# A change to a kernel

A Trainium2 kernel in raw Bass. Each change is traced through the code before it is run; then its result is given, and at the end why.

## The inputs

From the reference program:

~~~python
D_MODEL = 1024
BATCH = 1
SEQ = 512
DEPTH = 1
HEAD_DIM = 64
A_HEADS = 8
A_WIDTH = A_HEADS * HEAD_DIM
DECAY_LORA = 64
ICLR_LORA = 64
GATE_LORA = 160
GN_EPS = 64e-5
B_HEADS = 8
B_WIDTH = B_HEADS * HEAD_DIM
MOBA_BLOCK = 256
MOBA_TOP_K = 3
MOBA_Q_CHUNK = 16
FFN_HIDDEN = ((8 * D_MODEL // 3 + 255) // 256) * 256
RMS_EPS = 1e-6
SHIFT_WIDTH = 3 * A_WIDTH + DECAY_LORA + ICLR_LORA + GATE_LORA
PROJ_WIDTH = SHIFT_WIDTH + 3 * B_WIDTH + 2 * D_MODEL
kernel_name = "hybrid_rwkv7_moba_gated_block"
_drawn_inputs = setup_inputs
def setup_inputs(seed: int = 0) -> dict:
    key = jax.random.key(seed)
    ks = jax.random.split(key, 22)
    L = DEPTH
    f32 = jnp.float32
    def nrm(k, shape, scale):
        return jax.random.normal(k, shape, f32) * scale
    return {
        "x": nrm(ks[0], (BATCH, SEQ, D_MODEL), 1.0),
        "norm_mix_g": 1.0 + nrm(ks[1], (L, D_MODEL), 0.02),
        "w_in": nrm(ks[2], (L, D_MODEL, PROJ_WIDTH), D_MODEL ** -0.5),
        "mu_shift": jax.random.uniform(ks[3], (L, SHIFT_WIDTH), f32),
        "w0": jax.random.uniform(ks[4], (L, A_WIDTH), f32, -6.0, 0.0),
        "w_decay_up": nrm(ks[5], (L, DECAY_LORA, A_WIDTH), 0.5 * DECAY_LORA ** -0.5),
        "a0": nrm(ks[6], (L, A_WIDTH), 0.5),
        "w_iclr_up": nrm(ks[7], (L, ICLR_LORA, A_WIDTH), ICLR_LORA ** -0.5),
        "w_gate_up": nrm(ks[8], (L, GATE_LORA, A_WIDTH), GATE_LORA ** -0.5),
        "k_k": 0.85 + nrm(ks[9], (L, A_WIDTH), 0.05),
        "k_a": 1.0 + nrm(ks[10], (L, A_WIDTH), 0.05),
        "r_k": nrm(ks[11], (L, A_HEADS, HEAD_DIM), 0.1),
        "ln_x_w": 1.0 + nrm(ks[12], (L, A_WIDTH), 0.02),
        "ln_x_b": nrm(ks[13], (L, A_WIDTH), 0.02),
        "w_up_a": nrm(ks[14], (L, A_WIDTH, D_MODEL), A_WIDTH ** -0.5),
        "w_up_b": nrm(ks[15], (L, B_WIDTH, D_MODEL), B_WIDTH ** -0.5),
        "w_o": nrm(ks[16], (L, D_MODEL, D_MODEL), D_MODEL ** -0.5),
        "norm_ffn_g": 1.0 + nrm(ks[17], (L, D_MODEL), 0.02),
        "w_ffn_in": nrm(ks[18], (L, D_MODEL, 2 * FFN_HIDDEN), D_MODEL ** -0.5),
        "w_ffn_out": nrm(ks[19], (L, FFN_HIDDEN, D_MODEL), FFN_HIDDEN ** -0.5),
        "norm_final_g": 1.0 + nrm(ks[20], (D_MODEL,), 0.02),
    }
def setup_inputs(seed=0):
    import zlib
    import numpy as np
    out = dict(_drawn_inputs(seed))
    spreads = {}
    factors = {'norm_mix_g': 3.801,
     'w_decay_up': 7.212,
     'k_k': 27.079,
     'k_a': 3.041,
     'ln_x_w': 61.998,
     'ln_x_b': 59.278,
     'norm_ffn_g': 11.659,
     'norm_final_g': 8.763}
    for name, (base, spread) in spreads.items():
        noise = np.random.default_rng([zlib.crc32(name.encode()), seed]).standard_normal(out[name].shape)
        drawn = base * np.exp(spread * noise) if base else spread * noise
        out[name] = __import__('jax').numpy.asarray(drawn.astype(out[name].dtype))
    for name, factor in factors.items():
        out[name] = (out[name] * factor).astype(out[name].dtype)
    return out
~~~

## The kernel

This version passes the check below. Parts that the changes do not touch are left out, as marked.

~~~python
from contextlib import ExitStack
import concourse.bass as bass
from concourse import mybir
F32 = mybir.dt.float32
F32R = mybir.dt.float32r
U32 = mybir.dt.uint32
ALU = mybir.AluOpType
ACT = mybir.ActivationFunctionType
AX = mybir.AxisListType
P = 128
D = 1024
T = 512
KD = D // P
TT = T // P
HD = 64
AW = 512
NP_ = AW // P
NH = AW // HD
# ... lines 19 to 26 left out
QB = 32
# ... lines 28 to 36 left out
U_VB = 15
# ... lines 38 to 44 left out
N_SHIFT = 15
# ... lines 46 to 51 left out
LEAD = 3
# ... lines 53 to 59 left out
def build(nc, x, norm_mix_g, w_in, mu_shift, w0, w_decay_up, a0, w_iclr_up, w_gate_up, k_k, k_a, r_k,
# ... lines 61 to 65 left out
    with ExitStack() as ctx:
        at = [(nc.sbuf_base + 31) // 32 * 32]
        def sb(name, shape, dt=F32):
            t = nc.alloc_sbuf_tensor_at(name, shape, dt, offset=at[0])
            n = 4
            for s in shape[1:]:
                n *= s
            at[0] += (n + 31) // 32 * 32
            assert at[0] <= nc.sbuf_usable_end, (name, at[0])
            return t
        def sem(name):
            return ctx.enter_context(nc.semaphore(name))
        PS = ctx.enter_context(nc.psum_tensor("PS", [P, 8, 512], F32))
        ident = sb("ident", [P, P])
        blk1 = sb("blk1", [P, P])
# ... lines 81 to 98 left out
        at[0] = base
        lmix = sb("lmix", [P, 3, 512])
        assert at[0] <= mixers
        at[0] = base
        stage = sb("stage", [P, 2, NP_, T])
        at[0] = mixers
# ... lines 105 to 109 left out
        at[0] = mixers
        MT_rb = sb("MT_rb", [P, NH, 2, P])
        LK_rk = sb("LK_rk", [P, NH, 2, P])
        v_at = at[0]
# ... lines 114 to 121 stand in the diff
        loraT = sb("loraT", [P, T])
        resets = sb("resets", [P, T])
        at[0] = lora_at
        V_tok = sb("V_tok", [P, AW])
        B_tok = sb("B_tok", [P, AW])
        K_tok = sb("K_tok", [P, AW])
        kkE_R = sb("kkE_R", [P, NP_, TT, 2, P])
        Bt = sb("Bt", [P, NP_, T])
        Kt = sb("Kt", [P, NP_, T])
        rk = sb("rk", [P, NP_, T])
# ... lines 132 to 137 left out
        at[0] = base
        sq = sb("sq", [P, NP_, T])
        kk = sb("kk", [P, NP_, T])
        at[0] = scratch
        sg = sb("sg", [P, NP_, T])
        X = sb("X", [P, NP_, T])
        at[0] = scratch
        Mfull = sb("Mfull", [P, NP_, 2, TT, P])
        inverse_at = at[0]
        at[0] = scratch
        Tc = sb("Tc", [P, NP_, 2, TT, QB])
        TTc = sb("TTc", [P, NP_, 2, TT, QB])
        U_sb = sb("U_sb", [P, NH, HD])
        TmT = sb("TmT", [P, NH, P])
        S_sb = sb("S_sb", [P, NP_, HD])
        S_tmp = sb("S_tmp", [P, NP_, HD])
        assert at[0] <= inverse_at
        at[0] = inverse_at
        Mb = sb("Mb", [P, QB, QB])
        Tb = sb("Tb", [P, QB, QB])
        outer = sb("outer", [P, QB * QB])
        at[0] = inverse_at
# ... lines 160 to 167 stand in the diff
        top = (nc.sbuf_usable_end - TT * AW * 4) // 32 * 32
        assert at[0] <= top, (at[0], top)
        at[0] = top
        V_b = sb("V_b", [P, TT, AW])
        at[0] = top
        aT = sb("aT", [P, NP_, T])
        at[0] = mixers
        obT_hi = sb("obT_hi", [P, NP_, T], F32R)
        obT_lo = sb("obT_lo", [P, NP_, T], F32R)
        mixed = at[0]
        qkT = sb("qkT", [P, 2 * NP_, T])
        dist = sb("dist", [P, T])
        alibi = sb("alibi", [P, 2, T])
        sc = sb("sc", [P, 2, T])
        Pr = sb("Pr", [P, 2, T])
        PT = sb("PT", [P, 2, TT, P])
        nmax = sb("nmax", [P, 2, TT])
        rsum = sb("rsum", [P, 2, TT])
        rrec = sb("rrec", [P, 2, TT])
        O_sb = sb("O_sb", [P, TT, P])
        obf = sb("obf", [P, T])
        at[0] = mixed
        mixT_hi = sb("mixT_hi", [P, KD, T], F32R)
        mixT_lo = sb("mixT_lo", [P, KD, T], F32R)
        gmul = sb("gmul", [P, 2, 2, T])
        msum = sb("msum", [P, 2, T])
        mix_end = at[0]
        at[0] = base
# ... lines 196 to 202 left out
        at[0] = mix_end
        gates = sb("gates", [P, KD, 2, T])
        assert at[0] <= top
        at[0] = base
        xn2 = sb("xn2", [P, TT, D])
        junk2 = sb("junk2", [P, D])
        at[0] = base
# ... lines 210 to 234 left out
        hlo_ready = sem("hlo_ready")
# ... lines 236 to 241 stand in the diff
        dve_order = sem("dve_order")
        kkf_sq = sem("kkf_sq")
        nrm2_mm = sem("nrm2_mm")
        nrm2_ready = sem("nrm2_ready")
        nrm_ready = sem("nrm_ready")
        rinv_ready = sem("rinv_ready")
        kk_ready = sem("kk_ready")
# ... lines 249 to 252 left out
        X_ready = sem("X_ready")
# ... lines 254 to 260 stand in the diff
        R_ready = sem("R_ready")
        rk_ready = sem("rk_ready")
        gg_ready = sem("gg_ready")
        m_mm = sem("m_mm")
        m_even_ready = sem("m_even_ready")
        m_odd_ready = sem("m_odd_ready")
        m_stored = sem("m_stored")
        m_loaded = sem("m_loaded")
        T_eye = sem("T_eye")
# ... lines 270 to 279 left out
        tok_ready = sem("tok_ready")
# ... lines 281 to 284 left out
        g_mm = sem("g_mm")
# ... lines 286 to 289 left out
        S_ready = sem("S_ready")
        bonus_mm = sem("bonus_mm")
        bonv_ready = sem("bonv_ready")
        gate_mm = sem("gate_mm")
        gate_ready = sem("gate_ready")
        y_mm = sem("y_mm")
        yc_ready = sem("yc_ready")
# ... lines 297 to 303 left out
        ya_ready = sem("ya_ready")
        yahi_ready = sem("yahi_ready")
        yalo_ready = sem("yalo_ready")
        vb_ready = sem("vb_ready")
        fill_ready = sem("fill_ready")
# ... lines 309 to 344 left out
        def pc(name, i=0, n=None):
            o, k = PC[name]
            return par[:, o + i:o + i + (k if n is None else n)]
# ... lines 348 to 353 left out
        def cols(bank, shape, **k):
            return PS[:, bank, :].rearrange(shape, **k)
# ... lines 356 to 366 left out
        def _(sp):
# ... lines 368 to 396 left out
            sp.dma_start(wupg[:], w_gate_up[0].rearrange("(h p) c -> p h c", p=GH)).then_inc(lora_w_loaded, 16)
            for j in range(1, 12):
                load_cols(U_RKV + j, U_RKV + j, w_in, RKV_TILE[j] * P)
            def load_vb(j):
                u = U_VB + j
                slot = start_unit(u, u)
                for h in range(2):
                    sp.dma_start(wraw[:, slot, 512 * h:512 * h + 512],
                                 w_in[(2 * j + h) * P:(2 * j + h + 1) * P, C_VB:C_VB + AW])\
                      .then_inc(w_loaded[slot], 16)
# ... lines 407 to 409 left out
            def store_qk(n):
# ... lines 411 to 418 stand in the diff
                sp.dma_start(m_dram[q].rearrange("c i j -> i c j"),
                             Mfull[QB * q:QB * q + QB, :, :, :, QB * q:QB * q + QB].rearrange("i a b c j -> i (a b c) j"))\
                  .then_inc(m_stored, 16)
# ... lines 422 to 428 stand in the diff
            sp.dma_start(t_dram.rearrange("q c i j -> (q c) (i j)"), Tb[:].rearrange("b i j -> b (i j)"))\
# ... lines 430 to 450 left out
            sp.wait_ge(bonv_ready, TT)
# ... lines 452 to 492 left out
        def _(pool):
            n = [0]
            def link(ins):
                n[0] += 1
                ins.then_inc(pool_order, 1)
                pool.wait_ge(pool_order, n[0])
# ... lines 499 to 512 left out
            link(pool.memset(m_si[:], 1.0))
# ... lines 514 to 519 stand in the diff
                return t.rearrange("p (a b) -> p a b", b=P)
            def exponents(p):
                pool.wait_ge(X_ready, p + 1)
                link(pool.tensor_tensor(by_chunk(X[:, p, :]), by_chunk(X[:, p, :]), wide(x63[:, p, :]), ALU.subtract))
                pool.tensor_tensor(sg[:, p, :], X[:, p, :], sg[:, p, :], ALU.subtract).then_inc(P_ready, 1)
            def keys(p):
                pool.wait_ge(kk_ready, p + 1)
# ... lines 527 to 535 stand in the diff
                pool.tensor_tensor(gg[:, p, 0:TT - 1], kkE_R[:, p, 0:TT - 1, 1, P - 1], gmid[:, p, 1:TT], ALU.mult)\
                    .then_inc(gg_ready, 1)
                pool.wait_ge(gg_ready, p + 1)
                pool.wait_ge(mixed_ready, U_RKV + NP_ + p + 1)
                pool.tensor_tensor(kkE_R[:, p, :, 1, :], by_chunk(rkvT[:, p, :]), kkE_R[:, p, :, 1, :], ALU.mult)\
                    .then_inc(R_ready, 1)
                pool.wait_ge(amix_ready, p + 1)
# ... lines 543 to 554 stand in the diff
            pool.memset(TmT[:], 0.0).then_inc(T_zeros, 1)
            pool.wait_ge(rk_ready, NP_)
            pool.memset(MT_rb[:, :, 1, :], 0.0)
            pool.memset(LK_rk[:], 0.0).then_inc(score_zeros, 1)
# ... lines 559 to 576 left out
            def after_y(c):
                pool.wait_ge(yc_ready, c + 1)
                if c:
                    pool.wait_ge(yalo_ready, c)
                pool.tensor_tensor(ysq, yc[:], yc[:], ALU.mult).then_inc(ysq_ready, 1)
            def after_y2(c):
                pool.wait_ge(yrstd_ready, c + 1)
                pool.tensor_tensor(yT[:].rearrange("p i (two d) -> p two i d", two=2),
                                   yc[:].rearrange("p (two i) d -> p two i d", two=2),
# ... lines 586 to 596 stand in the diff
                    after_y3(c - 1)
# ... lines 598 to 606 left out
            pool.tensor_scalar(alibi[:, 0, :], dist[:], 0.5, None, ALU.mult).then_inc(alibi_ready, 1)
            pool.tensor_scalar(alibi[:, 1, :], dist[:], 0.25, None, ALU.mult).then_inc(alibi_ready, 1)
# ... lines 609 to 618 left out
        def _(act):
            def split_hi(u, fourth):
# ... lines 621 to 626 left out
                act.activation(w_hi[:, fourth % NSPL, 0:n], wraw[:, s, 0:n], ACT.Copy).then_inc(w_hi_ready, 1)
# ... lines 628 to 667 left out
            def lora_inputs():
                act.wait_ge(mixed_ready, U_LORA + 3)
                act.activation(loraT[0:HD, :], lmix[0:HD, 0, :], ACT.Tanh)
                act.activation(loraT[HD:P, :], lmix[HD:P, 0, :], ACT.Copy).then_inc(lora_ready, 1)
                act.activation(gdT[:], lmix[0:GH, 1:3, :], ACT.Sigmoid).then_inc(lora_ready, 1)
# ... lines 673 to 679 left out
            def key_squares(p):
                act.wait_ge(mixed_ready, U_RKV + p + 1)
                act.activation(sq[:, p, :], rkvT[:, NP_ + p, :], ACT.Square, scale=pc("k_k", p, 1)).then_inc(kkf_sq, 1)
            def by_chunk(t):
                return t.rearrange("p (a b) -> p a b", b=P)
            def exps(p):
                if p == 0:
                    act.wait_ge(X_ready, NP_)
                    act.activation(gmid[:], x63[:], ACT.Exp, scale=-CDEC).then_inc(gmid_ready, 1)
                act.wait_ge(P_ready, p + 1)
                act.activation(kkE_R[:, p, :, 1, :], by_chunk(X[:, p, :]), ACT.Exp, scale=-CDEC)
                act.activation(Kt[:, p, :], X[:, p, :], ACT.Exp, scale=CDEC)
                act.activation(kkE_R[:, p, :, 0, :], by_chunk(sg[:, p, :]), ACT.Exp, scale=-CDEC).then_inc(E_ready, 1)
            def norms(p):
# ... lines 694 to 704 stand in the diff
                   .then_inc(m_even_ready, 1)
            def tokens(c):
                for i, (dst, bank) in enumerate(((V_tok, 2), (B_tok, 3), (K_tok, 0))):
# ... lines 708 to 711 left out
                    act.activation(dst[:], PS[:, bank, :], ACT.Copy).then_inc(tok_ready, 1)
            def join_32(c, half):
# ... lines 714 to 718 left out
                act.activation(TmT[lo, :, hi], PS[lo, 6 + half, 256:512].rearrange("p (h c) -> p h c", c=QB),
                               ACT.Copy).then_inc(T_ready, 1)
# ... lines 721 to 725 left out
            def minus_u(c):
                for half in range(2):
# ... lines 728 to 730 left out
                        act.wait_ge(y_mm, c)
# ... lines 732 to 742 stand in the diff
            def y_affine(c):
# ... lines 744 to 750 left out
            def ya_hi(c):
                act.wait_ge(ya_ready, c + 1)
# ... lines 753 to 755 left out
                act.activation(yaT_hi[:, :, c * P:(c + 1) * P], yT[:], ACT.Copy).then_inc(yahi_ready, 1)
            for u in range(N_SHIFT):
# ... lines 758 to 761 left out
                    key_squares(u - 4)
# ... lines 763 to 784 stand in the diff
                act.activation(V_b[:, t, :], PS[:, VB_BANK[t], :], ACT.Copy).then_inc(vb_ready, 1)
            def fill_out(n):
# ... lines 787 to 789 left out
                act.activation(stage[:, n % 2, :, T - P:T], cols(1 if n % 2 else 7, "p (a b) -> p a b", b=P), ACT.Copy,
                               scale=1.0 if n % 2 else -HD ** -0.5).then_inc(fill_ready, 1)
            for c in range(TT):
# ... lines 793 to 796 left out
                split_hi(U_QK + 2 * c + LEAD, U_QK + 2 * c + LEAD)
                join_32(c, 0)
                join_32(c, 1)
                join_64(c, 0)
# ... lines 801 to 807 stand in the diff
                fill_out(2 * c + 1)
                ystd(c)
            split_hi(U_GATE + LEAD - 1, U_GATE + LEAD - 1)
# ... lines 811 to 813 left out
            def probs(h, t):
# ... lines 815 to 819 left out
                act.activation(Pr[:, k % 2, 0:n], sc[:, k % 2, 0:n], ACT.Exp, bias=nmax[:, h % 2, t:t + 1],
                               scale=-1.0, accum_out=rsum[:, h % 2, t:t + 1]).then_inc(Pr_ready, 1)
# ... lines 822 to 828 left out
            def ob_hi(p):
                act.wait_ge(obf_ready, p + 1)
                act.activation(obT_hi[:, p, :], obf[:], ACT.Copy).then_inc(obhi_ready, 1)
# ... lines 832 to 843 left out
            def mix_hi(k):
                act.wait_ge(msum_ready, k + 1)
                act.activation(mixT_hi[:, k, :], msum[:, k % 2, :], ACT.Copy).then_inc(mixhi_ready, 1)
# ... lines 847 to 878 left out
            for n in range(1, KD, 2):
                m = Z_ORDER[n]
                act.wait_ge(z_mm_out, n + 1)
                act.activation(zT[:, m, :], PS[:, m, :], ACT.Copy).then_inc(zT_ready, 1)
# ... lines 883 to 887 left out
        def _(dve):
            n = [0]
            def link(ins):
                n[0] += 1
                ins.then_inc(dve_order, 1)
                dve.wait_ge(dve_order, n[0])
            def split_lo(u, fourth):
                s, q = fourth % NRAW, fourth % NSPL
                dve.wait_ge(w_hi_ready, u + 1)
                n = unit_width(u)
                dve.tensor_tensor(w_lo[:, q, 0:n], wraw[:, s, 0:n], w_hi[:, q, 0:n].bitcast(F32), ALU.subtract)\
                   .then_inc(w_lo_ready, 1)
            def mean_square(which, t):
# ... lines 901 to 903 left out
                dve.tensor_scalar(s, s, 1.0 / D, RMS_EPS, ALU.mult, ALU.add).then_inc(ms_ready, 1)
            def norm(src, dst, which, t, tile=None):
# ... lines 906 to 911 left out
                if dst is not None:
                    dve.tensor_scalar(dst[:, tile, :], src[:, tile, :], r, None, ALU.mult).then_inc(xn_ready, 1)
# ... lines 914 to 927 left out
            dve.tensor_scalar(omka[:], pc("k_a"), -1.0, 1.0, ALU.mult, ALU.add).then_inc(omka_ready, 1)
# ... lines 929 to 935 left out
            def shift(u):
# ... lines 937 to 946 left out
                dve.scalar_tensor_tensor(out=dst[:, 1:T], in0=PS[0:np_, shift_bank(u), 0:T - 1], scalar=mu,
                                         in1=dst[:, 1:T], op0=ALU.mult, op1=ALU.add).then_inc(mixed_ready, 1)
            def decay_sums(p):
                dve.wait_ge(sg_ready, p + 1)
                if p == 0:
                    dve.wait_ge(zeros_ready, 1)
                link(dve.tensor_tensor_scan(X[:, p, :], resets[:], sg[:, p, :], 0.0, ALU.mult, ALU.add))
                dve.tensor_copy(x63[:, p, :], X[:, p, :].rearrange("p (a b) -> p a b", b=P)[:, :, HD - 1])\
                   .then_inc(X_ready, 1)
            def key_norm(p):
                dve.wait_ge(nrm2_mm, p + 1)
                dve.tensor_scalar(sq[:, p, :], PS[:, p % 2, :], 1e-24, None, ALU.max).then_inc(nrm2_ready, 1)
            def key_unit(p):
                dve.wait_ge(nrm_ready, p + 1)
                dve.reciprocal(sq[:, p, :], sq[:, p, :]).then_inc(rinv_ready, 1)
# ... lines 962 to 976 stand in the diff
                link(dve.tensor_tensor(o, Mb[:, j + 1:QB, j:j + 1].to_broadcast([P, n, w]),
                                       Tb[:, j:j + 1, 0:w].to_broadcast([P, n, w]), ALU.mult))
                ins = dve.tensor_tensor(Tb[:, j + 1:QB, 0:w], Tb[:, j + 1:QB, 0:w], o, ALU.subtract)
                if j < QB - 2:
# ... lines 981 to 999 left out
            def minus_32(c, half):
                r = slice(HD * half + QB, HD * half + HD)
                dve.wait_ge(pr_mm, 4 * c + half + 1)
                dve.tensor_scalar(PR[r].rearrange("p a h c -> p (a h) c")[:, :, 0:QB],
                                  PS[r, 4 + half, 0:256].rearrange("p (h c) -> p h c", c=QB), -1.0, None,
                                  ALU.mult).then_inc(pr_ready, 1)
            def minus_64(c, half):
                dve.wait_ge(pr_mm, 4 * c + 2 + half + 1)
                dve.tensor_scalar(PR[HD:P, half, :, 0:HD],
                                  PS[HD:P, 4 + half, 0:256].rearrange("p (h d) -> p h d", d=HD), -1.0, None, ALU.mult)\
                   .then_inc(pr_ready, 1)
            def state_g(c):
                for half in range(2):
# ... lines 1013 to 1024 stand in the diff
                dve.wait_ge(gg_ready, NP_)
                if c:
                    link(dve.tensor_tensor(S_tmp[:], src, S_sb[:], ALU.add))
                    dve.wait_ge(y_mm, c + 1)
                    dve.tensor_tensor(S_sb[:], S_tmp[:], wide(gg[:, :, c], HD), ALU.mult).then_inc(S_ready, 1)
                else:
                    dve.tensor_tensor(S_sb[:], src, wide(gg[:, :, c], HD), ALU.mult).then_inc(S_ready, 1)
            def y_centre(c):
# ... lines 1033 to 1038 left out
                dve.scalar_tensor_tensor(out=yc[:].rearrange("p (a b) d -> p a b d", a=2),
                                         in0=wide(ysum[:], HD).rearrange("p (a b) d -> p a b d", a=2),
                                         scalar=-1.0 / HD, in1=y.rearrange("p a (b d) -> p a b d", d=HD),
                                         op0=ALU.mult, op1=ALU.add).then_inc(yc_ready, 1)
            def y_var(c):
                dve.wait_ge(ysq_ready, c + 1)
                link(dve.tensor_reduce(yvar[:], ysq, AX.X, ALU.add))
                dve.tensor_scalar(yvar[:], yvar[:], 1.0 / HD, GN_EPS, ALU.mult, ALU.add).then_inc(yvar_ready, 1)
# ... lines 1047 to 1049 left out
            def ya_lo(c):
                cs = slice(c * P, (c + 1) * P)
                dve.wait_ge(yahi_ready, c + 1)
                dve.tensor_tensor(yaT_lo[:, :, cs], yT[:], yaT_hi[:, :, cs].bitcast(F32), ALU.subtract)\
# ... lines 1054 to 1087 stand in the diff
                if c == 0:
                    transposed()
                split_lo(U_QK + 2 * c + LEAD, U_QK + 2 * c + LEAD)
                minus_32(c, 0)
                minus_32(c, 1)
                minus_64(c, 0)
                minus_64(c, 1)
# ... lines 1095 to 1101 stand in the diff
                y_centre(c)
                y_var(c)
                y_rstd(c)
            split_lo(U_GATE + LEAD - 1, U_GATE + LEAD - 1)
            ya_lo(TT - 1)
            dve.memset(ss[:, 0, 0:1], 0.0).then_inc(gmul_ready, 2)
            def score_bias(h, t):
# ... lines 1109 to 1114 left out
                dve.tensor_tensor_reduce(sc[:, k % 2, 0:w], PS[:, 2 + k % 2, 0:w], alibi[:, h % 2, T - w:T],
                                         1.0, 3e38, ALU.add, ALU.min, nmax[:, h % 2, t:t + 1]).then_inc(sc_ready, 1)
            def attn_out(h):
# ... lines 1118 to 1123 left out
                dve.tensor_tensor(O_sb[:, :, HD * (h % 2):HD * (h % 2) + HD],
                                  PS[:, 6, 0:256].rearrange("p (t d) -> p t d", d=HD), wide(rrec[:, h % 2, :], HD),
                                  ALU.mult).then_inc(O_ready, 1)
# ... lines 1127 to 1169 left out
            for n, t in enumerate(WO_ORDER):
# ... lines 1171 to 1174 left out
                dve.tensor_tensor(x2[:, t, :].rearrange("p (a b) -> p a b", a=2),
                                  x2[:, t, :].rearrange("p (a b) -> p a b", a=2), PS[:, 2 * t:2 * t + 2, :],
                                  ALU.add).then_inc(x2_ready, 1)
# ... lines 1178 to 1210 left out
            def finish(t):
# ... lines 1212 to 1215 left out
                dve.scalar_tensor_tensor(out=fin[:, t, :], in0=x3[:, t, :], scalar=rstd[:, 2, t:t + 1],
                                         in1=gfin[:], op0=ALU.mult, op1=ALU.mult).then_inc(fin_ready, 1)
            for t in range(TT):
                dve.wait_ge(z_T, t + 1)
                dve.tensor_tensor(x3[:, t, :].rearrange("p (a b) -> p a b", a=2),
                                  x2[:, t, :].rearrange("p (a b) -> p a b", a=2), PS[:, 2 * t:2 * t + 2, :],
                                  ALU.add).then_inc(x3_ready, 1)
# ... lines 1223 to 1226 left out
        def _(pe):
# ... lines 1228 to 1268 left out
            def key_norm(p):
                pe.wait_ge(kkf_sq, p + 1)
                if p >= 2:
                    pe.wait_ge(nrm2_ready, p - 1)
# ... lines 1273 to 1279 stand in the diff
                else:
                    pe.wait_ge(sg_ready, NP_)
                    pe.wait_ge(a_ready, NP_)
                for c in range(TT):
                    for odd in range(2):
                        r = slice(HD * odd, HD * odd + HD)
                        ins = pe.matmul(PS[:, b + odd, c * P:(c + 1) * P], kkE_R[r, p, c, 0, :],
                                        Bt[r, p, c * P:(c + 1) * P], start=True, stop=True)
                        if c == TT - 1:
                            ins.then_inc(m_mm, 1)
            def scores(c):
                cs = slice(c * P, (c + 1) * P)
                def bank_free(q):
# ... lines 1293 to 1304 stand in the diff
                    bank_free(q)
# ... lines 1306 to 1317 left out
            def tokens(c):
                cs = slice(c * P, (c + 1) * P)
# ... lines 1320 to 1325 left out
            def products_32(c, half):
                lo, hi = slice(HD * half, HD * half + QB), slice(HD * half + QB, HD * half + HD)
                if half == 0:
                    pe.wait_ge(score_ready, 8 * c + 4)
                    if c == 0:
# ... lines 1331 to 1337 stand in the diff
                    pe.wait_ge(G_ready, 2 * (c - 1) + half + 1)
                for h in range(NH):
                    ins = pe.matmul(PS[hi, 4 + half, QB * h:QB * h + QB], MT_rb[lo, h, 0, hi], Tc[lo, h % 4, h // 4, c, :],
# ... lines 1341 to 1349 left out
            def merge_32(c, half):
# ... lines 1351 to 1354 left out
                else:
                    pe.wait_ge(m_odd_ready, NP_)
                if half:
                    pe.wait_ge(fill_ready, 2 * c + 1)
# ... lines 1359 to 1387 left out
            def solve(c):
                pe.wait_ge(tok_ready, 3 * c + 3)
                pe.wait_ge(score_ready, 8 * c + 8)
                if c:
# ... lines 1392 to 1414 stand in the diff
                    pe.wait_ge(T_ready, 4 * (c + 1))
# ... lines 1416 to 1420 left out
            def state(c):
                pe.wait_ge(U_ready, 2 * c + 2)
                for h in range(NH):
# ... lines 1424 to 1426 left out
                    pe.matmul(o, K_tok[:, hc], V_tok[:, hc], start=True, stop=False)
                    ins = pe.matmul(o, B_tok[:, hc], U_sb[:, 4 * (h % 2) + h // 2, :], start=False, stop=True)
                ins.then_inc(s_mm, 1)
# ... lines 1430 to 1446 stand in the diff
                if c + 1 < TT:
                    pe.wait_ge(score_ready, 8 * (c + 1) + 8)
# ... lines 1449 to 1452 left out
            for u in range(N_SHIFT):
                take(u)
                if u >= 3:
                    pe.wait_ge(mixed_ready, u - 1)
                project(u, u, shift_bank(u), GH if u in (U_LORA + 1, U_LORA + 2) else P, fresh=0 if u == 0 else None)\
                    .then_inc(w_used, 1)
                if u in (3, 4):
                    lora(2 * (u - 3))
# ... lines 1461 to 1469 stand in the diff
                take(u)
                if j == 0:
                    pe.wait_ge(nrm2_ready, NP_)
                    pe.wait_ge(mixed_ready, N_SHIFT - 1)
                    pe.wait_ge(m_even_ready, NP_)
                    pe.wait_ge(m_odd_ready, NP_)
                for kk_ in range(2):
                    k = 2 * j + kk_
                    w = slice(512 * kk_, 512 * kk_ + 512)
                    for t in range(TT):
                        ts = slice(t * P, (t + 1) * P)
# ... lines 1481 to 1486 stand in the diff
                    pe.wait_ge(vb_ready, TT)
# ... lines 1488 to 1511 left out
            def attn_scores(k):
# ... lines 1513 to 1518 left out
                else:
                    pe.wait_ge(vb_ready, TT)
                    pe.wait_ge(bonv_ready, TT)
                    pe.wait_ge(gate_ready, TT)
                pe.matmul(PS[:, 2 + k % 2, 0:P * (t + 1)], qkT[r, h - h % 2, t * P:(t + 1) * P],
                          qkT[r, h - h % 2 + 1, 0:P * (t + 1)], start=True, stop=True).then_inc(s_done, 1)
# ... lines 1525 to 1548 left out
            def gate(k):
# ... lines 1550 to 1552 left out
                if k % 2 == 0:
# ... lines 1554 to 1558 left out
                    else:
                        pe.wait_ge(vb_ready, 1)
# ... lines 1561 to 1664 left out
~~~

## The check

Each version is built for the chip and then run in the instruction-level simulator with its race detector on. The run must end, and the outputs must be finite and agree with the reference within bounds. A version can fail by a data race, a semaphore race, a deadlock, NaN or inf, wrong values, a read of memory that it has not written, or a refusal by the build. The simulator fills memory that was never written with NaN and refuses most reads of bytes that still belong to an earlier tile.

## Change 1, to the kernel above

~~~diff
--- before.py
+++ after.py
@@ -114,8 +114,13 @@
         at[0] = mixers
         rkvT = sb("rkvT", [P, 12, T])
         assert mixers + 8 * T * 4 == v_at
+        gate_at = at[0]
         wupg = sb("wupg", [GH, 2, AW])
         gdT = sb("gdT", [GH, 2, T])
+        gates_end = at[0]
+        at[0] = gate_at
+        gT = sb("gT", [P, NP_, T])
+        assert at[0] == gates_end
         m_si = sb("m_si", [P, 2, P])
         lora_at = at[0]
         wupda = sb("wupda", [P, AW])
@@ -160,8 +165,6 @@
         PR = sb("PR", [P, 2, 4, P])
         G_sb = PR[:, 0].rearrange("p h (two d) -> p (h two) d", two=2)
         Tm = sb("Tm", [P, NH, HD])
-        bonv = sb("bonv", [P, NP_, P])
-        gsb = sb("gsb", [P, NP_, P])
         yc = sb("yc", [P, NH, HD])
         yT = sb("yT", [P, NP_, P])
         ysq = yT[:].rearrange("p a (b d) -> p (a b) d", d=HD)
@@ -236,6 +239,7 @@
         tm_ready = sem("tm_ready")
         mixed_ready = sem("mixed_ready")
         omu_ready = sem("omu_ready")
+        r_scaled = sem("r_scaled")
         lora_ready = sem("lora_ready")
         zeros_ready = sem("zeros_ready")
         pool_order = sem("pool_order")
@@ -254,7 +258,8 @@
         gmid_ready = sem("gmid_ready")
         P_ready = sem("P_ready")
         E_ready = sem("E_ready")
-        B_kkE_ready = sem("B_kkE_ready")
+        B_ready = sem("B_ready")
+        kkE_ready = sem("kkE_ready")
         amix_ready = sem("amix_ready")
         kp_ready = sem("kp_ready")
         Kt_ready = sem("Kt_ready")
@@ -411,8 +416,7 @@
                 sp.wait_ge(fill_ready, n + 1)
                 sp.dma_start(qk_dram[n].rearrange("p (a b) -> p a b", a=NP_), stage[:, n % 2, :, T - P:T])\
                   .then_inc(qk_stored[n % 2], 16)
-            for j in range(3):
-                load_vb(j)
+            load_vb(0)
             sp.wait_ge(m_even_ready, NP_)
             sp.wait_ge(m_odd_ready, NP_)
             for q in range(NQ):
@@ -422,7 +426,8 @@
             sp.wait_ge(m_stored, 16 * NQ)
             sp.dma_start(Mb[:].rearrange("b i j -> b (i j)"), m_dram.rearrange("q c i j -> (q c) (i j)"))\
               .then_inc(m_loaded, 16)
-            load_vb(3)
+            for j in range(1, 4):
+                load_vb(j)
             for n in range(3):
                 load_qk(n)
             sp.wait_ge(T_done, 1)
@@ -514,6 +519,8 @@
             for i in range(2):
                 link(pool.affine_select(out=m_si[:, i, :], in_=m_si[:, i, :], compare_op=ALU.is_ge, fill=0.0,
                                         base=i - 1, pattern=[[1, P]], channel_multiplier=-1))
+            link(pool.memset(Tb[:], 0.0))
+            pool.memset(Tb[:].rearrange("b i j -> b (i j)")[:, 0:QB * QB:QB + 1], 1.0).then_inc(T_eye, 1)
             link(pool.memset(resets[:], 1.0))
             pool.memset(resets[:].rearrange("p (a b) -> p a b", b=P)[:, :, 0:1], 0.0).then_inc(zeros_ready, 1)
             def by_chunk(t):
@@ -527,9 +534,7 @@
                 pool.wait_ge(a_ready, p + 1)
                 link(pool.tensor_tensor(Bt[:, p, :], kk[:, p, :], aT[:, p, :], ALU.mult))
                 pool.wait_ge(E_ready, p + 1)
-                pool.tensor_tensor(Bt[:, p, :], Bt[:, p, :], Kt[:, p, :], ALU.mult)
-                pool.tensor_tensor(kkE_R[:, p, :, 0, :], by_chunk(kk[:, p, :]), kkE_R[:, p, :, 0, :], ALU.mult)\
-                    .then_inc(B_kkE_ready, 1)
+                pool.tensor_tensor(Bt[:, p, :], Bt[:, p, :], Kt[:, p, :], ALU.mult).then_inc(B_ready, 1)
             def rows(p):
                 if p == 0:
                     pool.wait_ge(gmid_ready, 1)
@@ -543,12 +548,13 @@
                 pool.tensor_tensor(rk[:, p, :], aT[:, p, :], rkvT[:, NP_ + p, :], ALU.mult).then_inc(kp_ready, 1)
                 pool.wait_ge(kp_ready, p + 1)
                 pool.tensor_tensor(Kt[:, p, :], rk[:, p, :], Kt[:, p, :], ALU.mult).then_inc(Kt_ready, 1)
+                pool.wait_ge(Kt_ready, p + 1)
+                pool.wait_ge(r_scaled, p + 1)
+                pool.tensor_tensor(rk[:, p, :], rk[:, p, :], rkvT[:, p, :], ALU.mult).then_inc(rk_ready, 1)
             for p in range(NP_):
                 exponents(p)
             for p in range(NP_):
                 keys(p)
-            link(pool.memset(Tb[:], 0.0))
-            pool.memset(Tb[:].rearrange("b i j -> b (i j)")[:, 0:QB * QB:QB + 1], 1.0).then_inc(T_eye, 1)
             for p in range(NP_):
                 rows(p)
             pool.wait_ge(m_stored, 16 * NQ)
@@ -586,11 +592,13 @@
                                    wide(yvar[:], HD).rearrange("p (two i) d -> p two i d", two=2),
                                    ALU.mult).then_inc(yn_ready, 1)
             def after_y3(c):
+                cs = slice(c * P, (c + 1) * P)
                 pool.wait_ge(yT_ready, c + 1)
-                pool.wait_ge(bonv_ready, c + 1)
-                link(pool.tensor_tensor(yT[:], yT[:], bonv[:], ALU.add))
-                pool.wait_ge(gate_ready, c + 1)
-                pool.tensor_tensor(yT[:], yT[:], gsb[:], ALU.mult).then_inc(ya_ready, 1)
+                if c == 0:
+                    pool.wait_ge(bonv_ready, NP_)
+                    pool.wait_ge(gate_ready, NP_)
+                link(pool.tensor_tensor(yT[:], yT[:], rk[:, :, cs], ALU.add))
+                pool.tensor_tensor(yT[:], yT[:], gT[:, :, cs], ALU.mult).then_inc(ya_ready, 1)
             for c in range(TT):
                 place_T(c)
                 if c:
@@ -694,11 +702,14 @@
                 act.wait_ge(nrm2_ready, p + 1)
                 act.activation(sq[:, p, :], sq[:, p, :], ACT.Sqrt).then_inc(nrm_ready, 1)
             def a_mix(p):
-                act.wait_ge(B_kkE_ready, p + 1)
+                act.wait_ge(B_ready, p + 1)
                 if p == 0:
                     act.wait_ge(omka_ready, 1)
                 act.activation(aT[:, p, :], aT[:, p, :], ACT.Identity, bias=omka[:, p:p + 1], scale=pc("k_a", p, 1))\
                    .then_inc(amix_ready, 1)
+            def row_scale(p):
+                act.wait_ge(R_ready, p + 1)
+                act.activation(rkvT[:, p, :], rkvT[:, p, :], ACT.Copy, scale=pc("r_k", p, 1)).then_inc(r_scaled, 1)
             def m_even(p):
                 act.wait_ge(m_mm, 2 * p + 1)
                 act.activation(Mfull[:, p, 0].rearrange("p c s -> p (c s)"), PS[:, 2 + 4 * (p % 2), :], ACT.Copy)\
@@ -732,11 +743,10 @@
                     act.activation(U_sb[:, 4 * half:4 * half + 4, :],
                                    PS[:, 6 + half, 0:256].rearrange("p (h d) -> p h d", d=HD), ACT.Copy,
                                    scale=-1.0).then_inc(U_ready, 1)
-            def gate_out(c):
-                act.wait_ge(gate_mm, c + 1)
-                if c:
-                    act.wait_ge(ya_ready, c)
-                act.activation(gsb[:].rearrange("p a b -> p (a b)"), PS[:, 3, :], ACT.Copy).then_inc(gate_ready, 1)
+            def gate_out(p):
+                if p == 0:
+                    act.wait_ge(gate_mm, 1)
+                act.activation(gT[:, p, :], PS[:, 1 + p, :], ACT.Copy).then_inc(gate_ready, 1)
             def ystd(c):
                 act.wait_ge(yvar_ready, c + 1)
                 act.activation(yvar[:], yvar[:], ACT.Sqrt).then_inc(ystd_ready, 1)
@@ -763,22 +773,28 @@
                 if u == 6:
                     norms(0)
                     norms(1)
-                if u == 9:
+                if u == 7:
+                    for p in range(NP_):
+                        exps(p)
+                if u == 8:
                     norms(2)
                     norms(3)
+                if u in (10, 12):
+                    for p in range(u - 10, u - 8):
+                        m_even(p)
+                        a_mix(p)
+                if u >= 13:
+                    for p in range(2 * (u - 13), 2 * (u - 13) + 2):
+                        row_scale(p)
                 keep_part(u)
                 if u in (3, 4):
                     sigmoids(2 * (u - 3))
                     sigmoids(2 * (u - 3) + 1)
-                if u in (7, 8):
-                    exps(2 * (u - 7))
-                    exps(2 * (u - 7) + 1)
-                if u in (11, 13):
-                    for p in range(u - 11, u - 9):
-                        m_even(p)
-                        a_mix(p)
             for j in range(4):
                 split_hi(U_VB + j + LEAD, U_VB + j + LEAD)
+                if j == 1:
+                    for p in range(NP_):
+                        gate_out(p)
             act.wait_ge(w_used, U_VB + 4)
             act.wait_ge(kp_ready, NP_)
             for t in range(TT):
@@ -801,7 +817,6 @@
                 join_64(c, 1)
                 if c:
                     ya_hi(c - 1)
-                gate_out(c)
                 minus_u(c)
                 if c + 1 < TT:
                     split_hi(U_QK + 2 * c + 1 + LEAD, U_QK + 2 * c + 1 + LEAD)
@@ -962,15 +977,17 @@
                 dve.wait_ge(rinv_ready, p + 1)
                 dve.scalar_tensor_tensor(out=kk[:, p, :], in0=rkvT[:, NP_ + p, :], scalar=pc("k_k", p, 1),
                                          in1=sq[:, p, :], op0=ALU.mult, op1=ALU.mult).then_inc(kk_ready, 1)
+            def key_rows(p):
+                dve.wait_ge(kk_ready, p + 1)
+                dve.wait_ge(E_ready, p + 1)
+                e = kkE_R[:, p, :, 0, :]
+                dve.tensor_tensor(e, kk[:, p, :].rearrange("p (a b) -> p a b", b=P), e, ALU.mult).then_inc(kkE_ready, 1)
             def m_odd(p):
                 dve.wait_ge(m_mm, 2 * p + 2)
+                if p == 0:
+                    dve.wait_ge(E_ready, NP_)
                 dve.tensor_copy(Mfull[:, p, 1].rearrange("p c s -> p (c s)"), PS[:, 3 + 4 * (p % 2), :])\
                    .then_inc(m_odd_ready, 1)
-            def row_bonus(p):
-                dve.wait_ge(kp_ready, p + 1)
-                dve.wait_ge(Kt_ready, p + 1)
-                dve.scalar_tensor_tensor(out=rk[:, p, :], in0=rkvT[:, p, :], scalar=pc("r_k", p, 1),
-                                         in1=rk[:, p, :], op0=ALU.mult, op1=ALU.mult).then_inc(rk_ready, 1)
             def eliminate(j):
                 n, w = QB - 1 - j, j + 1
                 o = outer[:, 0:n * w].rearrange("b (i c) -> b i c", c=w)
@@ -1013,12 +1030,9 @@
                     dve.wait_ge(g_mm, 2 * c + half + 1)
                     dve.tensor_copy(G_sb[:, 4 * half:4 * half + 4, :],
                                     PS[:, 4 + half, 0:256].rearrange("p (h d) -> p h d", d=HD)).then_inc(G_ready, 1)
-            def bonus(c):
-                dve.wait_ge(bonus_mm, c + 1)
-                if c:
-                    dve.wait_ge(ya_ready, c)
-                dve.tensor_tensor(bonv[:], cols(2, "p (a b) -> p a b", b=P), rkvT[:, 8:12, c * P:(c + 1) * P],
-                                  ALU.mult).then_inc(bonv_ready, 1)
+            def bonus(p):
+                dve.wait_ge(bonus_mm, p + 1)
+                dve.tensor_tensor(rk[:, p, :], PS[:, 1 + p, :], rkvT[:, 8 + p, :], ALU.mult).then_inc(bonv_ready, 1)
             def state(c):
                 src = PS[:, 0, 0:256].rearrange("p (a d) -> p a d", d=HD)
                 dve.wait_ge(s_mm, c + 1)
@@ -1054,34 +1068,38 @@
                    .then_inc(yalo_ready, 1)
             for u in range(N_SHIFT):
                 split_lo(u + LEAD, u + LEAD)
+                if u in (4, 5):
+                    decay_sums(2 * (u - 4))
+                    decay_sums(2 * (u - 4) + 1)
                 if u == 6:
                     key_norm(0)
                     key_norm(1)
                     key_unit(0)
-                if u == 9:
+                if u == 7:
+                    key_unit(1)
+                    key_rows(0)
+                    key_rows(1)
+                if u == 8:
                     key_norm(2)
                     key_norm(3)
+                    key_unit(2)
+                if u == 9:
+                    key_unit(3)
+                    key_rows(2)
+                    key_rows(3)
+                if u in (10, 12):
+                    m_odd(u - 10)
+                    m_odd(u - 9)
                 shift(u)
-                if u in (4, 5):
-                    decay_sums(2 * (u - 4))
-                    decay_sums(2 * (u - 4) + 1)
-                if u == 7:
-                    key_unit(1)
-                if u == 9:
-                    key_unit(2)
-                if u == 10:
-                    key_unit(3)
-                if u in (11, 13):
-                    m_odd(u - 11)
-                    m_odd(u - 10)
             dve.wait_ge(m_loaded, 16)
             dve.wait_ge(T_eye, 1)
             for j in range(QB - 1):
-                if j % 8 == 0:
-                    split_lo(U_VB + j // 8 + LEAD, U_VB + j // 8 + LEAD)
+                if j in (0, 9, 17, 24):
+                    late = (0, 9, 17, 24).index(j)
+                    split_lo(U_VB + late + LEAD, U_VB + late + LEAD)
                 eliminate(j)
             for p in range(NP_):
-                row_bonus(p)
+                bonus(p)
             for c in range(TT):
                 more = c + 1 < TT
                 scores(c)
@@ -1095,7 +1113,6 @@
                 if c:
                     ya_lo(c - 1)
                 state_g(c)
-                bonus(c)
                 if more:
                     split_lo(U_QK + 2 * c + 1 + LEAD, U_QK + 2 * c + 1 + LEAD)
                     state(c)
@@ -1273,7 +1290,8 @@
                 pe.matmul(PS[:, p % 2, :], blk1[:], sq[:, p, :], start=True, stop=True).then_inc(nrm2_mm, 1)
             def key_products(p):
                 b = 2 + 4 * (p % 2)
-                pe.wait_ge(B_kkE_ready, p + 1)
+                pe.wait_ge(B_ready, p + 1)
+                pe.wait_ge(kkE_ready, p + 1)
                 if p >= 2:
                     pe.wait_ge(m_even_ready, p - 1)
                     pe.wait_ge(m_odd_ready, p - 1)
@@ -1293,12 +1311,11 @@
                     if q >= 4:
                         pe.wait_ge(score_ready, 8 * c + q - 3)
                     elif c:
-                        pe.wait_ge(*((S_ready, c), (yc_ready, c), (bonv_ready, c), (gate_ready, c))[q])
+                        pe.wait_ge(*((S_ready, c), (yc_ready, c), (tok_ready, 3 * c), (tok_ready, 3 * c))[q])
                     else:
-                        pe.wait_ge(*((vb_ready, 1), (nrm2_ready, NP_), (m_even_ready, NP_), (m_odd_ready, NP_))[q])
+                        pe.wait_ge(*((vb_ready, 1), (bonv_ready, 1), (bonv_ready, 2), (bonv_ready, 3))[q])
                 fill(c, 0, 0, 2)
                 if c == 0:
-                    pe.wait_ge(B_kkE_ready, NP_)
                     pe.wait_ge(R_ready, NP_)
                     pe.wait_ge(Kt_ready, NP_)
                 for q in range(0, 8, 2):
@@ -1331,7 +1348,7 @@
                         pe.wait_ge(t_loaded, 16 * NQ)
                         pe.wait_ge(TTc_ready, 1)
                         pe.wait_ge(vb_ready, TT)
-                        pe.wait_ge(mixed_ready, N_SHIFT)
+                        pe.wait_ge(bonv_ready, NP_)
                     else:
                         pe.wait_ge(yc_ready, c)
                 if c:
@@ -1392,23 +1409,20 @@
                     pe.wait_ge(S_ready, c)
                 pe.wait_ge(pr_ready, 4 * (c + 1))
                 for odd in range(2):
-                    r = slice(HD * odd, HD * odd + HD)
                     for i in range(4):
                         h = 2 * i + odd
-                        o = PS[:, 4 + odd, i * HD:(i + 1) * HD]
-                        ins = pe.matmul(o, LK_rk[:, 4 * odd + i, 0, :], V_tok[:, h * HD:(h + 1) * HD], start=True,
-                                        stop=c == 0)
-                        if c:
-                            ins = pe.matmul(o, kkE_R[r, i, c, 0, :], S_sb[r, i, :], start=False, stop=True)
-                    ins.then_inc(g_mm, 1)
-                pe.wait_ge(rk_ready, NP_)
-                pe.matmul(cols(2, "p (a b) -> p a b", b=P), blk1[:], rk[:, :, c * P:(c + 1) * P], start=True, stop=True)\
-                  .then_inc(bonus_mm, 1)
-                for p in range(NP_):
-                    for k in range(2):
-                        ins = pe.matmul(PS[:, 3, p * P:(p + 1) * P], wupg[:, k, p * P:(p + 1) * P],
-                                        gdT[:, k, c * P:(c + 1) * P], start=k == 0, stop=k == 1)
-                ins.then_inc(gate_mm, 1)
+                        ins = pe.matmul(PS[:, 4 + odd, i * HD:(i + 1) * HD], LK_rk[:, 4 * odd + i, 0, :],
+                                        V_tok[:, h * HD:(h + 1) * HD], start=i == 0 or c == 0, stop=c == 0)
+                    if c == 0:
+                        ins.then_inc(g_mm, 1)
+                if c:
+                    for i in range(4):
+                        for odd in range(2):
+                            r = slice(HD * odd, HD * odd + HD)
+                            ins = pe.matmul(PS[:, 4 + odd, i * HD:(i + 1) * HD], kkE_R[r, i, c, 0, :], S_sb[r, i, :],
+                                            start=False, stop=i == 3)
+                            if i == 3:
+                                ins.then_inc(g_mm, 1)
                 fill(c, 1, 4, 1)
                 for half in range(2):
                     pe.wait_ge(G_ready, 2 * c + half + 1)
@@ -1430,17 +1444,19 @@
             def outputs(c):
                 pe.wait_ge(U_ready, 2 * c + 2)
                 pe.wait_ge(G_ready, 2 * c + 1)
+                pe.wait_ge(fill_ready, 2 * c + 2)
                 for odd, bank in ((1, 4), (0, 1)):
-                    if bank == 1:
-                        pe.wait_ge(fill_ready, 2 * c + 2)
-                    r = slice(HD * odd, HD * odd + HD)
                     for i in range(4):
                         h, sh = 2 * i + odd, 4 * odd + i
                         o = PS[:, bank, i * HD:(i + 1) * HD]
-                        pe.matmul(o, LK_rk[:, sh, 1, :], V_tok[:, h * HD:(h + 1) * HD], start=True, stop=False)
-                        ins = pe.matmul(o, MT_rb[:, sh, 1, :], U_sb[:, sh, :], start=False, stop=c == 0)
-                        if c:
-                            ins = pe.matmul(o, kkE_R[r, i, c, 1, :], S_sb[r, i, :], start=False, stop=True)
+                        pe.matmul(o, LK_rk[:, sh, 1, :], V_tok[:, h * HD:(h + 1) * HD], start=i == 0, stop=False)
+                        ins = pe.matmul(o, MT_rb[:, sh, 1, :], U_sb[:, sh, :], start=False, stop=c == 0 and i == 3)
+                if c:
+                    for i in range(4):
+                        for odd, bank in ((1, 4), (0, 1)):
+                            r = slice(HD * odd, HD * odd + HD)
+                            ins = pe.matmul(PS[:, bank, i * HD:(i + 1) * HD], kkE_R[r, i, c, 1, :], S_sb[r, i, :],
+                                            start=False, stop=i == 3)
                 ins.then_inc(y_mm, 1)
             def y_T(c):
                 pe.wait_ge(yn_ready, c + 1)
@@ -1461,9 +1477,20 @@
                     lora(2 * (u - 3) + 1)
                 if 4 <= u < 8:
                     key_norm(u - 4)
-                if u in (10, 12):
-                    key_products(u - 10)
+                if u in (9, 11):
                     key_products(u - 9)
+                    key_products(u - 8)
+            def gate_rows():
+                pe.wait_ge(mixed_ready, N_SHIFT)
+                for p in range(NP_):
+                    for k in range(2):
+                        ins = pe.matmul(PS[:, 1 + p, :], wupg[:, k, p * P:(p + 1) * P], gdT[:, k, :],
+                                        start=k == 0, stop=k == 1)
+                ins.then_inc(gate_mm, 1)
+            def bonus_rows(p):
+                pe.wait_ge(rk_ready, p + 1)
+                pe.wait_ge(gate_ready, p + 1)
+                pe.matmul(PS[:, 1 + p, :], blk1[:], rk[:, p, :], start=True, stop=True).then_inc(bonus_mm, 1)
             for j in range(4):
                 u = U_VB + j
                 q = u % NSPL
@@ -1481,6 +1508,11 @@
                         ins = three(PS[:, VB_BANK[t], :], hT_hi[:, k, ts], hT_lo[:, k, ts], w_hi[:, q, w], w_lo[:, q, w],
                                     k == 0, k == KD - 1)
                 ins.then_inc(w_used, 1)
+                if j == 0:
+                    gate_rows()
+                if j == 2:
+                    for p in range(NP_):
+                        bonus_rows(p)
             for c in range(TT):
                 more = c + 1 < TT
                 if c == 0:
~~~

### Trace

1. Hunks in order.
- SBUF: gT [P,4,512] is laid over wupg and gdT; bonv and gsb go away.
- Semaphores: r_scaled is new; B_kkE_ready splits into B_ready and kkE_ready.
- SP: one load_vb before the m_dram stores, three after.
- Pool: Tb is initialised early, keys(p) loses the kkE product, rows(p) gains the r·k product into rk, and after_y3 reads rk and gT for every chunk.
- ACT: a_mix waits on B_ready, row_scale is new, gate_out runs four times into gT from banks 1 to 4, exps/m_even/a_mix move.
- DVE: key_rows is new, row_bonus is gone, bonus(p) writes rk before the chunk loop.
- PE: new waits in key_products, scores and products_32; solve and outputs regroup accumulation; gate_rows and bonus_rows are new.

2. gT size. wupg holds 2·512·4 = 4096 bytes and gdT 4096; gT holds 4·512·4 = 8192, so the assert holds. Could gate_out overwrite operands of a running matmul? `act.wait_ge(gate_mm, 1)` follows an increment on the last of eight matmuls, and the Trainium skill's TensorE page says matmuls complete in program order. That closes it.

3. Banks for gate_rows. Bank 1 was freed by nrm2_ready, banks 2 and 3 by m_even_ready and m_odd_ready, all waited at j == 0, and bank 4 by `pe.wait_ge(mixed_ready, N_SHIFT)`. VB_BANK is not printed; the old waits (mixed_ready N_SHIFT-1 before VB, N_SHIFT before bank 4) fit a set without bank 4. bonus_rows(p) reuses bank 1+p after gate_ready p+1. scores(0) frees banks 1, 2, 3 by bonv_ready 1, 2, 3; products_32 frees bank 4 by bonv_ready 4.

4. Later chunks. Bank 2 at scores(1) waits tok_ready 3, and the previous users of banks 2 and 3 are tokens(0), evacuated by then. Scores' own copies are covered by score_ready in solve.

5. The key path. PE at u=9 needs B_ready 1, 2 and kkE_ready 1, 2; key_rows(0) and (1) run on DVE at u=7 after ACT's exps at u=7, which need only X_ready 4 (DVE u=5) and Pool's P_ready. At u=11, key_products(2) needs m_even_ready 1 from ACT u=10 and kkE_ready 3 from DVE u=9. No cycle. Mfull covers sg and X; m_odd waits E_ready 4 at p=0, and m_even waits m_mm, which PE increments only after its wait on mixed_ready 8, itself behind exps by way of tm_ready 8.

6. rows and row_scale. Pool p=0 increments R_ready to 1, later waits r_scaled 1; ACT row_scale(0) at u=13 waits R_ready 1. Pool p=1 follows, then row_scale(1). The last pair runs at u=14. r is scaled only after R_ready, so R uses unscaled r. Order and values agree with the removed row_bonus.

7. SP order. Unit 16 is loaded only after m_stored, and ACT wants it in split_hi at u=13. The SP wait needs m_even(3) and m_odd(3), issued at u=12. So SP is released before that demand.

8. Accumulation. Bank 5 with c=1: i=0 has start=True and clears the bank's bits, i=1..3 overwrite on clear bits, then S_sb products add. The K=64 pairs alternate rows 64-127 into one bank and rows 0-63 into another, so row tiles do not share a bank. outputs does the same with banks 4 and 1.

9. Early Tb memset. Whether an input tile lies over Tb at that moment depends on allocations left out. Not decidable here.

10. Lifetime of rk. From v_at: wupg/gdT end at 16384, m_si at 17408, the token tiles at 23552, kkE_R at 39936, Bt at 48128, Kt at 56320, rk at 64512. Attention buffers from `mixed` (= mixers + 2·8192 = v_at) end near 39008, clear of rk. gates starts at v_at + 45056 and does cover rk, but its writes are in unprinted lines, which may follow ya_hi(3).

11. Lifetime of gT. qkT [P,8,512] starts at v_at and takes 16384 bytes. Bytes 0-8191 are the V third of rkvT; bytes 8192-16383, tiles 4 to 7, are exactly gT. What holds the loads of qkT until gT is dead? The last reader is Pool's after_y3(3): `pool.tensor_tensor(yT[:], yT[:], gT[:, :, cs], ALU.mult).then_inc(ya_ready, 1)`. The required order is ya_ready 4.

12. The old order. The last reads of wupg and gdT were solve(3)'s gate matmuls. ACT's gate_out(3) waited for them and preceded fill_out(7), so SP's `sp.wait_ge(fill_ready, n + 1)` with n=7 covered them. V was read by DVE's bonus(3), which ACT does not order; hence `sp.wait_ge(bonv_ready, TT)`. Those two waits made qkT's whole range safe.

13. The new order. bonv_ready reaches 4 before the chunk loop, as does gate_ready. fill_ready 8 follows minus_u(3) on ACT, while after_y3(3) comes only after outputs(3), y_centre, y_var, ystd, y_rstd, after_y2 and y_T(3). Neither remaining wait stands behind Pool's read. The SP line is unchanged, and it sits after the stores as the guard before the qkT reload. The Q/K DMA can therefore write tiles 4 to 7 over chunk 3's gates while Pool still has to read them.

14. Could a slot wait order it? The unit loads near there wait on split_hi and split_lo work. The first after the loop, U_GATE+LEAD-1, follows ystd(3)/y_rstd(3) but precedes `ya_lo(TT - 1)`, so it does not imply ya_ready 4. SP lines around the load are left out; none is in the diff, and the old program had no need of a ya_ready wait there.

15. The attention bank waits on PE, also on bonv_ready and gate_ready, lost their late meaning too, but banks 2 and 3 were last used by scores and tokens, waited on by PE in solve(3). No second fault there.

16. Weighing. Steps 2 to 8 close; steps 9 and 10 rest on unseen lines. Steps 11 to 14 leave the SP write to qkT unordered against Pool's read of gT in chunk 3, a write-after-read race that the detector should report whether or not the timing happens to be kind. A pass would need an unprinted SP wait past ya_ready 4. The forecast is a data race.

Verdict before the run: it fails with a data race (chance of passing: 22 in 100).

### Result

The version read memory that it had not written, or went out of bounds.

~~~text
RuntimeError: Attempt to read data for sbuf tensor gT_76 (id: 33) accessed memory that's potentially conflicting with
  - qkT_115 (line 69, 
~~~

## Trying a fix

Steps 11 to 14 found it: gT_76 (id 33) is read after qkT_115 claims its bytes. Line 69 is qkT's allocation in sb; the message is cut there and names no reader. SP's bonv_ready 4 must become ya_ready 4, behind Pool's last read.

~~~diff
--- before.py
+++ after.py
@@ -454,5 +454,5 @@
             load_cols(U_GATE + 2, U_GATE + 2, w_in, C_GA + P)
             sp.wait_ge(y_mm, TT)
-            sp.wait_ge(bonv_ready, TT)
+            sp.wait_ge(ya_ready, TT)
             for i in range(2):
                 sp.wait_ge(qk_stored[i], 16 * NP_)
~~~

ya_ready 4 follows Pool's last gT product, and Pool's earlier bonv_ready 4 wait keeps the V reads ordered too. No space changes. The risk is a deadlock: ACT likely runs y_affine(3) after splitting unit U_GATE+LEAD-1, so SP must have issued that load before this wait. The eight Q/K stores make that placement likely. Overwrites of rk by gates remain a smaller unseen risk. Chance of passing: 80 in 100.

The patched version passed the check.

The run confirms that waiting for `ya_ready` 4 cures the fault without a deadlock; it was not made on a chip. It gives up an overlap: any load behind this line, even one into the V third alone, now waits for Pool's last gate product. "must become" is too strong: an added wait, or tiles placed apart, could serve too. The context of the fix's diff settles one guess: `LEAD` is 3, so unit U_GATE+LEAD-1 is the one of `load_cols(U_GATE + 2, U_GATE + 2, w_in, C_GA + P)`, which SP issues before this wait. Where ACT runs `y_affine(3)` stays a guess at left-out lines.

## Why change 1 failed

The rule is the checker's: most reads of bytes taken by another tile are refused, as the section on the check says. Before the change, ACT's `gate_out(3)` waited for the last matmuls on `wupg` and `gdT` ahead of `fill_out(7)`, so `fill_ready` 8 guarded those bytes. A chip could be harmed too, since in the failing version nothing printed orders the load behind the gate read (not run).

The trace in hindsight. Steps 11 to 13 reached the cause and their byte counts hold. The wrong step is 16: "a write-after-read race that the detector should report whether or not the timing happens to be kind". It assumed that the race detector speaks first. The simulator also "refuses most reads of bytes that still belong to an earlier tile", and the message here is such a refusal, not a race report.

Step 14 looked for a slot wait past `ya_ready` 4 and rightly found none printed. No second fault was named, and none showed: the patched version changes one SP wait, leaves the code of steps 2 to 8 as it was, and passes.

To carry over. When a per-chunk buffer becomes a whole-sequence one laid over dead operands, find its last reader and check that every later tile on those bytes waits for it. If the later tile's write comes first, the checker may refuse the read rather than report a race.
